# A change to a kernel

A Trainium2 kernel in Tile. Each change is traced through the code before it is run; then its result is given, and at the end why.

## The inputs

From the reference program:

~~~python
D_MODEL = 1024
BATCH = 1
SEQ = 256
DEPTH = 1
MEM_LEN = 256
D_MIX = D_MODEL
DSA_HEADS = 8
DSA_HEAD_DIM = 64
IDX_HEADS = 8
IDX_DIM = 32
TOPK_MAX = 256
Q_BLOCK = 128
GLA_HEADS = 4
GLA_DK = 64
GLA_DV = 128
GLA_GATE_RANK = 16
GLA_GATE_TEMP = 16.0
GLA_CHUNK = 64
ROPE_THETA = 500000.0
ROPE_FRACTION = 4
XATTN_HEADS = 4
XATTN_HEAD_DIM = D_MODEL // XATTN_HEADS
PEER_N_KEYS = 128
PEER_N_EXPERTS = PEER_N_KEYS * PEER_N_KEYS
PEER_HEADS = 8
PEER_D_KEY = 256
PEER_TOPK = 16
PEER_BLOCK = 128
LN_EPS = 1e-5
RMS_EPS = 1e-6
DEEPNORM_ALPHA = (2.0 * DEPTH) ** 0.25
DEEPNORM_BETA = (8.0 * DEPTH) ** -0.25
IN_SPLITS = (
    DSA_HEADS * DSA_HEAD_DIM,
    DSA_HEADS * DSA_HEAD_DIM,
    DSA_HEADS * DSA_HEAD_DIM,
    IDX_HEADS * IDX_DIM,
    IDX_DIM,
    IDX_HEADS,
    GLA_HEADS * GLA_DK,
    GLA_HEADS * GLA_DK,
    GLA_HEADS * GLA_DV,
    GLA_GATE_RANK,
    GLA_HEADS * GLA_DV,
)
IN_WIDTH = sum(IN_SPLITS)
kernel_name = "hybrid_dsa_gla_peer_deepnorm"
~~~

The reference program's inputs, by name, type and shape:

~~~text
x: float32 [1, 256, 1024]
positions: int32 [1, 256]
mem: float32 [1, 256, 1024]
w_in: float32 [1, 1024, 3384]
gla_gate_up: float32 [1, 16, 256]
gla_gate_bias: float32 [1, 256]
gla_norm_g: float32 [1, 128]
w_out: float32 [1, 1024, 1024]
ln_mix_g: float32 [1, 1024]
ln_mix_b: float32 [1, 1024]
xattn_w_q: float32 [1, 1024, 1024]
xattn_w_k: float32 [1, 1024, 1024]
xattn_w_v: float32 [1, 1024, 1024]
xattn_w_o: float32 [1, 1024, 1024]
ln_mem_g: float32 [1, 1024]
ln_mem_b: float32 [1, 1024]
peer_w_query: float32 [1, 1024, 2048]
peer_sub_keys_1: float32 [1, 128, 128]
peer_sub_keys_2: float32 [1, 128, 128]
peer_expert_down: float32 [1, 16384, 1024]
peer_expert_up: float32 [1, 16384, 1024]
ln_ffn_g: float32 [1, 1024]
ln_ffn_b: float32 [1, 1024]
~~~

## The kernel

This version passes the check below. Parts that the changes do not touch are left out, as marked.

~~~python
import itertools
import math
from contextlib import ExitStack
import numpy as np
import concourse.bacc as _bacc
import concourse.bass as bass
import concourse.tile as _tile
from concourse import mybir
from concourse._compat import with_exitstack
from concourse.bass_utils import run_bass_kernel_spmd
FT = mybir.dt.float32
FR = mybir.dt.float32r
BF = mybir.dt.bfloat16
I32 = mybir.dt.int32
U32 = mybir.dt.uint32
AF = mybir.ActivationFunctionType
OP = mybir.AluOpType
AX = mybir.AxisListType
PSUM = bass.MemoryType.PSUM
S, DM = 256, 1024
CD = 640
CH, CG = CD // 2, DM - CD
NEG = -1.0e30
GONE = -3.0e38
QP = 0
ND = 18
UGB = 4
KV = (3, 5, 7, 8, 9)
KL = 1
UM = (3, 2, 4)
ALPHA = 2.0 ** 0.25
MAGIC = 12582912.0
TWO_PI_1 = 6.28125
# ... lines 34 to 36 left out
PI_LIM = 3.1415925
@with_exitstack
def kernel_body(ctx: ExitStack, tc, I, out):
    nc = tc.nc
    vec, act, pe, gp = nc.vector, nc.scalar, nc.tensor, nc.gpsimd
    ctxA, ctxB, ctxP, ctxH = [ExitStack() for _ in range(4)]
    consts = ctx.enter_context(tc.tile_pool(name="consts", bufs=1))
    keep = ctx.enter_context(tc.tile_pool(name="keep", bufs=2))
    gath = ctx.enter_context(tc.tile_pool(name="gath", bufs=5))
    ugat = ctx.enter_context(tc.tile_pool(name="ugat", bufs=3))
    wpool = ctxA.enter_context(tc.tile_pool(name="wpool", bufs=3))
    pers = ctxA.enter_context(tc.tile_pool(name="pers", bufs=1))
    work = ctxA.enter_context(tc.tile_pool(name="work", bufs=1))
    small = ctxA.enter_context(tc.tile_pool(name="small", bufs=2))
    pmm = ctxP.enter_context(tc.tile_pool(name="pmm", bufs=4, space=PSUM))
    psm = ctxP.enter_context(tc.tile_pool(name="psm", bufs=4, space=PSUM))
    def mmt(name="mm"):
        return pmm.tile([128, 512], FT, tag="mm", name=name)
    def smt(name="sm"):
        return psm.tile([128, 512], FT, tag="sm", name=name)
    def load(pool, name, shape, dt=FT, src=None, tag=None, eng=None):
        t = pool.tile(shape, dt, name=name, tag=tag or name)
        (eng or nc.sync).dma_start(out=t, in_=I[name] if src is None else src)
        return t
    def bcast_row(ap, n):
        return bass.AP(tensor=ap.tensor, offset=ap.offset, ap=[[0, 128], [1, n]])
    def wget(nm):
        if nm in first:
            return first.pop(nm)
        src = I[nm]
        t = wpool.tile([128, 8, 256], FT, tag="w", name="w")
        nc.sync.dma_start(out=t[:, :, :src.shape[2]], in_=src)
        return t
    xT = wpool.tile([128, 8, S], FT, tag="w", name="xT")
    w0 = wpool.tile([128, 8, 256], FT, tag="w", name="w0")
    for k in range(2):
        nc.sync.dma_start(out=xT[:, 4 * k:4 * k + 4], in_=I["xT"][:, 4 * k:4 * k + 4])
        nc.sync.dma_start(out=w0[:, 4 * k:4 * k + 4], in_=I["w0a"][:, 4 * k:4 * k + 4])
    first = {}
    first.update(w0a=w0, w0b=wget("w0b"))
    freq = load(pers, "freq", [128, 12])
    ident = load(consts, "ident", [128, 128])
    causn = load(pers, "causn", [128, 128])
    gup = load(pers, "gup", [16, 256])
    gbias = load(pers, "gbias", [128, 2])
    rst = load(pers, "rst", [128, 256])
    gmask = load(pers, "gmask", [128, 128], I32)
    ng = load(pers, "ng", [128, 128], src=bcast_row(I["ng"], 128))
    iot = load(consts, "iot", [128, 128])
    keysT = load(pers, "keysT", [128, 2, 128])
    kiT = pers.tile([128, S], FT, name="kiT")
    kT = pers.tile([128, 4, S], FT, name="kT")
    vD = pers.tile([128, 2, 512], FT, name="vD")
    xkT = pers.tile([128, 8, 256], FT, name="xkT")
    xv = pers.tile([128, 2, DM], FT, name="xv")
    attnz = pers.tile([128, 4, 128], FT, name="attnz")
    gp.memset(attnz, 0.0)
    state = [pers.tile([128, 2, 128], FT, name="st%d" % i) for i in range(3)]
    def rsqrt(dst, src, eps, n, small):
        a = small.tile([128, n], FT, tag="rsa%d" % n, name="rsa")
        y = small.tile([128, n], FT, tag="rsy%d" % n, name="rsy")
        t = small.tile([128, n], FT, tag="rst%d" % n, name="rst_")
        vec.tensor_scalar(a, src, float(eps), None, op0=OP.add)
        yi, ai = y.bitcast(I32), a.bitcast(I32)
        vec.tensor_scalar(yi, ai, 1, None, op0=OP.arith_shift_right)
        vec.tensor_scalar(yi, yi, -1, 0x5F3759DF, op0=OP.mult, op1=OP.add)
        for it in range(3):
            if n == 1:
                vec.scalar_tensor_tensor(t, y, a, y, op0=OP.mult, op1=OP.mult)
            else:
                vec.tensor_mul(t, y, y)
                vec.tensor_mul(t, t, a)
            vec.tensor_scalar(t, t, -0.5, 1.5, op0=OP.mult, op1=OP.add)
            vec.tensor_mul(dst if it == 2 else y, y, t)
    def norm_rows(row):
        gb = wpool.tile([128, 2, DM], FT, tag="w", name="ln")
        for i in range(2):
            nc.sync.dma_start(out=gb[:, i], in_=bcast_row(I["lnr"][row + i:row + i + 1, :], DM))
        return gb[:, 0], gb[:, 1]
    def layer_norm(r, gb, dst, small):
        st = small.tile([128, 2, 6], FT, tag="bn", name="bn")
        for i in range(2):
            vec.bn_stats(out=st[:, i], in_=r[:, i * 512:(i + 1) * 512])
        mv = small.tile([128, 2], FT, tag="mv", name="mv")
        vec.bn_aggr(out=mv, in_=st)
        rs = small.tile([128, 1], FT, tag="rs", name="rs")
        rsqrt(rs, mv[:, 1:2], 1e-5, 1, small)
        for i in range(2):
            js = slice(i * 512, (i + 1) * 512)
            vec.scalar_tensor_tensor(r[:, js], r[:, js], mv[:, 0:1], gb[0][:, js], op0=OP.subtract, op1=OP.mult)
            vec.scalar_tensor_tensor(dst[:, js], r[:, js], rs, gb[1][:, js], op0=OP.mult, op1=OP.add)
    def rotary(x, half, cs, sn, n):
        x1, x2 = x[:, :, 0:half], x[:, :, half:2 * half]
        cb = cs[:, None, :].to_broadcast([128, n, half])
        sb = sn[:, None, :].to_broadcast([128, n, half])
        t = [work.tile([128, n, half], FT, tag="ro%d%d" % (half, i), name="ro") for i in range(4)]
        vec.tensor_mul(t[0], x1, cb)
        vec.tensor_mul(t[1], x2, sb)
        vec.tensor_mul(t[2], x2, cb)
        vec.tensor_mul(t[3], x1, sb)
        vec.tensor_sub(x1, t[0], t[1])
        vec.tensor_add(x2, t[2], t[3])
    def softmax_rows(ps, scale, nh, nk, bias, p, h0, step=1):
        pv = ps[:, :nh * nk].rearrange("p (h s) -> p h s", h=nh)
        mx = small.tile([128, nh], FT, tag="mx%d" % nh, name="mx")
        nm = small.tile([128, nh], FT, tag="nm%d" % nh, name="nm")
        sm = small.tile([128, nh], FT, tag="sm%d" % nh, name="sm")
        if bias is not None:
            lm = work.tile([128, nh, nk], FT, tag="lm", name="lm")
            vec.tensor_tensor(lm, pv, bias[:, None, :nk].to_broadcast([128, nh, nk]), op=OP.add)
        else:
            lm = pv
        vec.tensor_reduce(out=mx, in_=lm, axis=AX.X, op=OP.max)
        vec.tensor_scalar(nm, mx, -scale, None, op0=OP.mult)
        for h in range(nh):
            act.activation(p[:, h0 + h * step, :nk], lm[:, h, :], AF.Exp, scale=scale, bias=nm[:, h:h + 1],
                           accum_out=sm[:, h:h + 1])
        vec.reciprocal(sm, sm)
        for h in range(nh):
            vec.tensor_scalar(p[:, h0 + h * step, :nk], p[:, h0 + h * step, :nk], sm[:, h:h + 1], None, op0=OP.mult)
    def split(src, n):
        hi = gath.tile([128, 4, n], FR, tag="gd", name="whi")
        lo = gath.tile([128, 4, n], FR, tag="gd", name="wlo")
        act.activation(hi, src, AF.Copy)
        vec.tensor_sub(lo, src, hi.bitcast(FT))
        return hi, lo
    def pair(name):
        return [wpool.tile([128, 8, S], FR, tag="sp", name=name + h, bufs=4) for h in "hl"]
    def split_to(x, cs, ts, src):
        act.activation(x[0][:, cs, ts], src, AF.Copy)
        vec.tensor_sub(x[1][:, cs, ts], src, x[0][:, cs, ts].bitcast(FT))
    def parts(a, b):
        return ((a[0], b[0]), (a[0], b[1]), (a[1], b[0]))
    def proj(xP, nms, ps):
        o = 0
        for nm in nms:
            w = wget(nm)
            n = I[nm].shape[2]
            for k in range(2):
                wp = split(w[:, 4 * k:4 * k + 4, :n], n)
                for b in range(2):
                    for c in range(4):
                        for m, (l, r) in enumerate(parts(xP, wp)):
                            pe.matmul(ps[b][:, o:o + n], lhsT=l[:, 4 * k + c, b * 128:(b + 1) * 128], rhs=r[:, c, :],
                                      start=(k == 0 and c == 0 and m == 0), stop=(k == 1 and c == 3 and m == 2))
            o += n
    def projT(nm, xP, ps):
        w = wget(nm)
        for k in range(2):
            wp = split(w[:, 4 * k:4 * k + 4, :], 256)
            products_T(wp[0], wp[1], xP, ps, k)
    def products_T(hi, lo, xP, ps, k):
        for e in range(2):
            for c in range(4):
                for m, (l, r) in enumerate(parts((hi, lo), xP)):
                    pe.matmul(ps[e][:, 0:S], lhsT=l[:, c, e * 128:(e + 1) * 128], rhs=r[:, 4 * k + c, :],
                              start=(k == 0 and c == 0 and m == 0), stop=(k == 1 and c == 3 and m == 2))
    def transpose8(src, x, b):
        for g in range(2):
            p = smt("tp")
            for i in range(4):
                c = 4 * g + i
                pe.transpose(p[:, i * 128:(i + 1) * 128], src[:, c * 128:(c + 1) * 128], ident)
            split_to(x, slice(4 * g, 4 * g + 4), TS[b], p.rearrange("p (c t) -> p c t", c=4))
    TS = [slice(0, 128), slice(128, 256)]
    B2 = range(2)
    def rr(*gens):
        gens = list(gens)
        while gens:
            for g in list(gens):
                if next(g, "end") == "end":
                    gens.remove(g)
            yield
    def two(fn):
        return rr(fn(0), fn(1))
    H2, PK = {}, {}
    V = [dict(), dict()]
    def angles(b):
        pos = load(small, "positions", [128, 1], I32, src=I["positions"][TS[b], :])
        cs = work.tile([128, 12], FT, tag="cs", name="cs", bufs=2)
        sn = work.tile([128, 12], FT, tag="sn", name="sn", bufs=2)
        pf = small.tile([128, 1], FT, tag="pf", name="pf")
        an = small.tile([128, 12], FT, tag="an", name="an")
        kk = small.tile([128, 12], FT, tag="kk", name="kk")
        vec.tensor_copy(pf, pos)
        vec.tensor_scalar(an, freq, pf, None, op0=OP.mult)
        vec.tensor_scalar(kk, an, 1.0 / (2.0 * math.pi), MAGIC, op0=OP.mult, op1=OP.add)
        vec.tensor_scalar(kk, kk, MAGIC, None, op0=OP.subtract)
        for cc in (TWO_PI_1, TWO_PI_2, TWO_PI_3):
            vec.scalar_tensor_tensor(an, kk, -cc, an, op0=OP.mult, op1=OP.add)
        vec.tensor_scalar(an, an, PI_LIM, -PI_LIM, op0=OP.min, op1=OP.max)
        act.activation(sn, an, AF.Sin)
        vec.scalar_tensor_tensor(an, an, -1.0, an, op0=OP.mult, op1=OP.max)
        vec.tensor_scalar(an, an, -1.0, math.pi / 2, op0=OP.mult, op1=OP.add)
        act.activation(cs, an, AF.Sin)
        V[b]["cs"], V[b]["sn"] = cs, sn
    def proj_in(nms, name, shape, n, bufs=2):
        ps = [mmt() for _ in B2]
        proj(xP, nms, ps)
        for b in B2:
            t = V[b][name]
            act.activation(t, ps[b][:, :n] if len(t.shape) == 2 else
                           ps[b][:, :n].rearrange("p (h d) -> p h d", d=t.shape[2]), AF.Copy)
    def index_keys(b):
        qi, ts = V[b]["qi"], TS[b]
        rotary(qi[:, :288].rearrange("p (h d) -> p h d", d=32), 4, V[b]["cs"][:, 8:12], V[b]["sn"][:, 8:12], 9)
        k4 = work.tile([128, 4, 32], FT, tag="k4", name="k4")
        vec.tensor_copy(k4, qi[:, None, 256:288].to_broadcast([128, 4, 32]))
        pt = smt("tp")
# ... lines 246 to 249 left out
        qiT = V[b]["qiT"] = work.tile([128, 2, 128], FT, tag="qiT", name="qiT", bufs=2)
        vec.tensor_copy(qiT, pt[:, 0:256].rearrange("p (a t) -> p a t", a=2))
        vec.tensor_copy(kiT[:, ts], pt[:, 256:384])
        glr = V[b]["glr"] = small.tile([16, 128], FT, tag="glr", name="glr")
        vec.tensor_copy(glr, pt[:16, 384:512])
    def index_select(b):
        ts, nk = TS[b], 128 * (b + 1)
        qiT, qi = V[b]["qiT"], V[b]["qi"]
        wi = small.tile([128, 8], FT, tag="wi", name="wi")
        vec.tensor_scalar(wi, qi[:, 288:296], 8 ** -0.5, None, op0=OP.mult)
        sc = V[b]["sc"] = work.tile([128, 256], FT, tag="sc", name="sc", bufs=2)
        for g in range(4):
# ... lines 262 to 266 left out
            rl = work.tile([128, 2, 256], FT, tag="rl", name="rl", bufs=2)
# ... lines 268 to 278 left out
        m8 = small.tile([128, 8], FT, tag="m8", name="m8")
# ... lines 280 to 288 left out
    def sparse_attention(b):
# ... lines 290 to 292 left out
        qT = work.tile([128, 4, 128], FT, tag="qT", name="qT", bufs=2)
        for i, dst in ((0, qT), (1, kT[:, :, ts])):
# ... lines 295 to 300 left out
        for gg in range(2):
            pp = work.tile([128, 4, 256], FT, tag="pp", name="pp", bufs=3)
# ... lines 303 to 311 left out
            for g in range(2):
# ... lines 313 to 317 left out
                pT = work.tile([128, 2, 2, 128], FT, tag="pT", name="pT", bufs=2)
# ... lines 319 to 328 left out
    def linear_attention(b):
        ts = TS[b]
        glr, gqk, gr, gv = V[b]["glr"], gqkT[:, :, ts], V[b]["gr"], V[b]["gv"]
# ... lines 332 to 335 left out
        gl = [work.tile([128, 4, 256], FT, tag="pp", name="gl", bufs=3) for _ in range(2)]
# ... lines 337 to 342 left out
        act.activation(za, za, AF.Exp, scale=-1.0)
        act.activation(za, za, AF.Ln, bias=1.0)
        vec.scalar_tensor_tensor(z, z, 0.0, za, op0=OP.min, op1=OP.subtract)
        bc = col(2).rearrange("p (a b c) -> p a b c", a=2, b=2)
        vec.tensor_tensor_scan(col(2), rst, col(0), 0.0, op0=OP.mult, op1=OP.add)
        bl = small.tile([128, 2, 2], FT, tag="bl", name="bl")
        vec.tensor_scalar(bl, bc[:, :, :, 63], 1.0 / 16, None, op0=OP.mult)
        dec = small.tile([128, 2, 2], FT, tag="dec", name="dec")
        act.activation(dec, bl, AF.Exp)
        e1, e2, e3 = [col(k).rearrange("p (a b c) -> p a b c", a=2, b=2) for k in (3, 4, 5)]
        act.activation(e1, bc, AF.Exp, scale=1.0 / 16)
        act.activation(e2, bc, AF.Exp, scale=-1.0 / 16)
# ... lines 355 to 359 left out
        qd = work.tile([128, 2, 128], FT, tag="qd", name="qd", bufs=2)
# ... lines 361 to 376 left out
        ket = work.tile([128, 2, 128], FT, tag="ket", name="ket")
# ... lines 378 to 415 left out
        sq = work.tile([128, 4, 128], FT, tag="rl", name="sq", bufs=2)
        ms = small.tile([128, 4], FT, tag="ms", name="ms")
# ... lines 418 to 420 left out
        rt = small.tile([128, 4], FT, tag="rr", name="rr")
        rsqrt(rt, ms, 1e-6, 4, small)
        yield
        yg = work.tile([128, 512], FT, tag="lm", name="yg")
# ... lines 425 to 427 left out
        sg = work.tile([128, 512], FT, tag="rl", name="sg", bufs=2)
        act.activation(sg, gr, AF.Exp, scale=-1.0)
        vec.tensor_scalar(sg, sg, 1.0, None, op0=OP.add)
# ... lines 431 to 433 left out
        pt = smt("tp")
# ... lines 435 to 438 left out
    def memory_keys():
# ... lines 440 to 449 left out
        for i in range(4):
# ... lines 451 to 454 left out
            yield
    def residual(xP_, nm, src, dst):
        for i in range(2):
            ps = [mmt() for _ in B2]
            proj(xP_, ["%s%d" % (nm, 2 * i), "%s%d" % (nm, 2 * i + 1)], ps)
            cs = slice(i * 512, (i + 1) * 512)
            for b in B2:
                vec.scalar_tensor_tensor(dst[b][:, cs], src[b][:, cs], ALPHA, ps[b], op0=OP.mult, op1=OP.add)
    def memory_attention(b):
        ts = TS[b]
        px = [None, None]
        for i in range(2):
            px[i] = work.tile([128, 4, 256], FT, tag="pp", name="px", bufs=3)
# ... lines 468 to 480 left out
            pT = work.tile([128, 2, 2, 128], FT, tag="pT", name="pT", bufs=2)
# ... lines 482 to 492 left out
    def pick(b, h0, n):
        ei, gt, sel = PK[b]["ei"], PK[b]["gt"], PK[b]["sel"]
        hs = slice(h0 * 16, (h0 + n) * 16)
        v = small.tile([128, n, 2, 16], FT, tag="v16", name="v16")
        ix = small.tile([128, n, 2, 16], U32, tag="i16", name="i16")
        ixf = small.tile([128, n, 2, 16], BF, tag="i16f", name="i16f")
        rows = [(S12[b, h0 + i][:, e, :], v[:, i, e, :], ix[:, i, e, :]) for i in range(n) for e in range(2)]
        yield from best16(rows, 3)
        act.copy(ixf, ix)
        cd = work.tile([128, n, 16, 16], FT, tag="lm", name="cd", bufs=1)
        for i in range(n):
            vec.tensor_tensor(cd[:, i], v[:, i, 0, :, None].to_broadcast([128, 16, 16]),
                              v[:, i, 1, None, :].to_broadcast([128, 16, 16]), op=OP.add)
        yield
        tv = small.tile([128, n, 16], FT, tag="tv", name="tv")
        tp = small.tile([128, n, 16], U32, tag="tpi", name="tpi")
        yield from best16([(cd[:, i].rearrange("p a b -> p (a b)"), tv[:, i], tp[:, i]) for i in range(n)], 2)
        ab = small.tile([128, 2, n * 16], U32, tag="ab", name="ab")
        abf = small.tile([128, 2, n * 16], BF, tag="abf", name="abf")
        tpf = tp.rearrange("p n r -> p (n r)")
        vec.tensor_scalar(ab[:, 0, :], tpf, 4, None, op0=OP.logical_shift_right)
        vec.tensor_scalar(ab[:, 1, :], tpf, 15, None, op0=OP.bitwise_and)
        act.copy(abf, ab)
        ohs = [work.tile([128, n, 16, 16], BF, tag="rl", name="oh", bufs=2) for _ in range(2)]
        for e in range(2):
            vec.tensor_tensor(ohs[e].rearrange("p n r c -> p (n r) c"),
                              abf[:, e, :, None].to_broadcast([128, n * 16, 16]),
                              iob[:, None, :].to_broadcast([128, n * 16, 16]), op=OP.is_equal)
            yield
        for e in range(2):
            for i in range(n):
                vec.tensor_tensor(ohs[e][:, i], ohs[e][:, i], ixf[:, i, e, None, :].to_broadcast([128, 16, 16]),
                                  op=OP.mult)
            yield
        for e in range(2):
            vec.tensor_reduce(out=sel[:, e, hs], in_=ohs[e].rearrange("p n r c -> p (n r) c"), axis=AX.X, op=OP.add)
            yield
        vec.scalar_tensor_tensor(ei[:, hs], sel[:, 0, hs], 128.0, sel[:, 1, hs], op0=OP.mult, op1=OP.add)
        nmx = small.tile([128, n], FT, tag="nmx", name="nmx")
        sm = small.tile([128, n], FT, tag="gsm", name="gsm")
        act.mul(nmx, tv[:, :, 0], -1.0)
        for i in range(n):
            h = h0 + i
            act.activation(gt[:, h * 16:(h + 1) * 16], tv[:, i], AF.Exp, bias=nmx[:, i:i + 1], accum_out=sm[:, i:i + 1])
        vec.reciprocal(sm, sm)
        gh = gt[:, hs].rearrange("p (n r) -> p n r", n=n)
        vec.tensor_tensor(gh, gh, sm[:, :, None].to_broadcast([128, n, 16]), op=OP.mult)
    def best16(rows, every):
        n = 0
        for k in range(2):
            ks = slice(8 * k, 8 * k + 8)
            for what in range(3 - k):
                for s, v, i in rows:
                    if what == 0:
                        vec.max(out=v[:, ks], in_=s)
                    elif what == 1:
                        vec.max_index(out=i[:, ks], in_max=v[:, ks], in_values=s)
                    else:
                        vec.match_replace(out=s, in_to_replace=v[:, ks], in_values=s, imm_value=GONE)
                    n += 1
                    if n % every == 0:
                        yield
    def picked(b):
        pt = smt("tp")
        for e in range(2):
            pe.transpose(pt[:, e * 128:(e + 1) * 128], PK[b]["sel"][:, e, :], ident)
        ixT = PK[b]["ixT"] = keep.tile([128, 128], FT, tag="ixT", name="ixT")
        nix = PK[b]["nix"] = keep.tile([128, 128], FT, tag="nix", name="nix")
        act.copy(ixT, pt[:, 0:128])
        act.mul(nix, pt[:, 128:256], -1.0)
    def take(g, n):
        for _ in range(n):
            next(g, None)
    def drain(*gens):
        for g in gens:
            for _ in g:
                pass
    xP = pair("xP")
    for k in range(2):
        split_to(xP, slice(4 * k, 4 * k + 4), slice(None), xT[:, 4 * k:4 * k + 4])
    for b in B2:
        V[b]["qi"] = work.tile([128, 312], FT, tag="qi", name="qi", bufs=2)
        V[b]["qk"] = work.tile([128, 16, 64], FT, tag="r1", name="qk", bufs=2)
        V[b]["gr"] = work.tile([128, 512], FT, tag="gr", name="gr", bufs=2)
        V[b]["gv"] = work.tile([128, 512], FT, tag="gv", name="gv", bufs=2)
        V[b]["v"] = vD[:, b, :]
        V[b]["q"], V[b]["k"] = V[b]["qk"][:, 0:8, :], V[b]["qk"][:, 8:16, :]
    proj_in(["w0a", "w0b"], "qi", None, 312)
    for b in B2:
        angles(b)
        index_keys(b)
    gqkT = work.tile([128, 4, S], FT, tag="gqk", name="gqkT")
    def proj_gqk():
        for i, nm in enumerate(("w4a", "w4b")):
            ps = [mmt(), mmt()]
            projT(nm, xP, ps)
            for e in range(2):
                act.copy(gqkT[:, 2 * i + e, :], ps[e][:, 0:S])
    sel2 = two(index_select)
    att = two(sparse_attention)
    gla = itertools.chain(linear_attention(0), linear_attention(1))
    proj_in(["w1a", "w1b"], "q", None, 512)
    take(sel2, 1)
    proj_in(["w2a", "w2b"], "k", None, 512)
    take(sel2, 1)
    proj_gqk()
    proj_in(["w3a", "w3b"], "v", None, 512)
    drain(sel2)
    xb = [load(work, "x", [128, DM], src=I["x"][TS[b], :], tag="xb%d" % b) for b in B2]
    yP = pair("yP")
    take(att, 1)
    proj_in(["w6a", "w6b"], "gv", None, 512)
    take(att, 1)
    proj_in(["w5a", "w5b"], "gr", None, 512)
    mk = memory_keys()
    for i in range(12):
        take(att, 1)
        take(gla, 1)
        take(mk, i in KV)
    drain(att, gla)
    r1 = [work.tile([128, DM], FT, tag="r1", name="r1", bufs=2) for _ in B2]
    gb = norm_rows(0)
    residual(yP, "wo", xb, r1)
    h1 = [work.tile([128, DM], FT, tag="xb%d" % b, name="h1") for b in B2]
    hP = pair("hP")
    take(mk, KL)
    for b in B2:
        layer_norm(r1[b], gb, h1[b], small)
        transpose8(h1[b], hP, b)
        take(mk, 1)
    drain(mk)
    xqT = wpool.tile([128, 8, S], FT, tag="sp", name="xqT", bufs=4)
    for i in range(4):
        ps = [mmt(), mmt()]
        projT("xq%d" % i, hP, ps)
        for e in range(2):
            act.copy(xqT[:, 2 * i + e, :], ps[e][:, 0:S])
    oP = pair("oP")
    drain(two(memory_attention))
    r2 = [work.tile([128, DM], FT, tag="r1", name="r2", bufs=2) for _ in B2]
    gb = norm_rows(2)
    residual(oP, "xo", h1, r2)
    h2P = pair("h2P")
    for b in B2:
        H2[b] = keep.tile([128, DM], FT, tag="h2", name="h2")
        layer_norm(r2[b], gb, H2[b], small)
        transpose8(H2[b], h2P, b)
    ctxP.close()
    pacc = ctx.enter_context(tc.tile_pool(name="pacc", bufs=1, space=PSUM))
    pwb = ctx.enter_context(tc.tile_pool(name="pwb", bufs=3, space=PSUM))
    ph2 = ctxH.enter_context(tc.tile_pool(name="ph2", bufs=1, space=PSUM))
    pmm = ctxP.enter_context(tc.tile_pool(name="pqm", bufs=2, space=PSUM))
    psm = pwb
    for b in B2:
        PK[b] = dict(ei=keep.tile([128, 128], I32, tag="ei", name="ei"),
                     gt=keep.tile([128, 128], FT, tag="gt", name="gt"),
                     wt=keep.tile([128, 128], FT, tag="wt", name="wt"),
                     dots=keep.tile([128, 128], FT, tag="dots", name="dots"),
                     sel=work.tile([128, 2, 128], FT, tag="qi", name="sel", bufs=2))
    S12 = {}
    s1b = [[work.tile([128, 4, 2, 128], FT, tag=t, name="s1b", bufs=n) for t, n in (("pp", 3), u)]
           for u in (("xb0", 1), ("xb1", 1))]
    def query(h):
        ps = [mmt(), mmt()]
        w = wget("pq%d" % h)
        for k in range(2):
            wp = wpool.tile([128, 2, 4, 256], FR, tag="sp", name="wp", bufs=4)
            act.activation(wp[:, 0], w[:, 4 * k:4 * k + 4], AF.Copy)
            (gp if 1 <= h <= QP else vec).tensor_sub(wp[:, 1], w[:, 4 * k:4 * k + 4], wp[:, 0].bitcast(FT))
            products_T(wp[:, 0], wp[:, 1], h2P, ps, k)
        pqT = work.tile([128, 2, S], FT, tag="gr", name="pqT", bufs=2)
        for e in range(2):
            act.copy(pqT[:, e, :], ps[e][:, 0:S])
        for b in B2:
            p = smt("ks")
            for e in range(2):
                pe.matmul(p[:, e * 128:(e + 1) * 128], lhsT=pqT[:, e, TS[b]], rhs=keysT[:, e, :],
                          start=True, stop=True)
            S12[b, h] = s1b[b][h // 4][:, h % 4]
            act.copy(S12[b, h], p[:, 0:256].rearrange("p (e n) -> p e n", e=2))
    junk = consts.tile([128, DM], BF, name="junk")
    def down(b):
        ei, dots, wt, gt = [PK[b][k] for k in ("ei", "dots", "wt", "gt")]
        hp = ph2.tile([128, DM], FT, tag="h2p", name="h2p")
        for c in range(2):
            act.copy(hp[:, c * 512:(c + 1) * 512], H2[b][:, c * 512:(c + 1) * 512])
        for k in range(128):
            g = gath.tile([128, DM], FT, tag="gd", name="gd")
            gp.indirect_dma_start(out=g, out_offset=None, in_=I["dn"],
                                  in_offset=bass.IndirectOffsetOnAxis(ap=ei[:, k:k + 1], axis=0))
            vec.tensor_tensor_reduce(out=junk, in0=g, in1=hp, scale=1.0, scalar=0.0, op0=OP.mult, op1=OP.add,
                                     accum_out=dots[:, k:k + 1])
            if k % 16 == 15:
                hs = slice(k - 15, k + 1)
                act.activation(wt[:, hs], dots[:, hs], AF.Gelu)
                vec.tensor_mul(wt[:, hs], wt[:, hs], gt[:, hs])
            yield
    def up_row(b, k, pool):
        g = pool.tile([128, CG], FT, tag="gu", name="gu")
        gp.indirect_dma_start(out=g, out_offset=None, in_=I["upg"],
                              in_offset=bass.IndirectOffsetOnAxis(ap=PK[b]["ei"][:, k:k + 1], axis=0))
        return g
    yg0 = pacc.tile([128, CG], FT, name="yg0")
    def up_rows_pe(b):
        for k in range(128):
            g = up_row(b, k, ugat)
            d = ugat.tile([128, 128], FT, tag="dg", name="dg")
            act.activation(d, ident, AF.Copy, scale=PK[b]["wt"][:, k:k + 1])
            pe.matmul(yg0, lhsT=d, rhs=g, start=(k == 0), stop=(k == 127))
            yield
    gd0, gd1, gu0 = down(0), down(1), up_rows_pe(0)
    iob = small.tile([128, 16], BF, tag="iob", name="iob", bufs=1)
    act.copy(iob, iot[:, 0:16])
    query(0)
    query(1)
    drain(pick(0, 0, 2))
    query(2)
    query(3)
    for i in range(1, 8):
        if i < 3:
            query(2 * i + 2)
            query(2 * i + 3)
        for j, _ in enumerate(pick(i // 4, 2 * (i % 4), 2)):
            take(gd0, j < ND)
            take(gu0, i > 1 and j % UM[0] < UM[1])
        if i == 3:
            picked(0)
    picked(1)
    drain(gd0)
    ctxP.close()
    ctxA.close()
    big = ctxB.enter_context(tc.tile_pool(name="big", bufs=1))
    ust = ctxB.enter_context(tc.tile_pool(name="ust", bufs=2))
    ugb = ctxB.enter_context(tc.tile_pool(name="ugb", bufs=UGB))
    sml = ctxB.enter_context(tc.tile_pool(name="sml", bufs=3))
    W = big.tile([128, 128, S], FT, name="W")
    yg1 = big.tile([128, CG], FT, name="yg1")
    def second_keys(b, g):
        nix = PK[b]["nix"]
        o = W[:, :, b * 128 + 4 * g:b * 128 + 4 * g + 4]
        for j in range(4):
            t = 4 * g + j
            act.activation(o[:, :, j], iot, AF.Abs, bias=nix[:, t:t + 1])
        act.activation(o, o, AF.Relu, scale=-1.0, bias=1.0)
    def weights(b):
        ixT = PK[b]["ixT"]
        pt = smt("tr")
        pe.transpose(pt[:, 0:128], PK[b]["wt"], ident)
        wT = sml.tile([128, 128], FT, tag="wT", name="wT", bufs=1)
        vec.tensor_copy(wT, pt[:, 0:128])
        yield
        for t0 in range(0, 128, 4):
            p = smt("wb")
            if b == 0:
                second_keys(0, t0 // 4)
            for j in range(4):
                t = t0 + j
                a = sml.tile([128, 128], FT, tag="oa", name="oa", bufs=6)
                vec.tensor_scalar(a, iot, ixT[:, t:t + 1], wT[:, t:t + 1], op0=OP.is_equal, op1=OP.mult)
                pe.matmul(p[:, j * 128:(j + 1) * 128], lhsT=W[:, :, b * 128 + t], rhs=a, start=True, stop=True)
            act.activation(W[:, :, b * 128 + t0:b * 128 + t0 + 4], p.rearrange("p (j i) -> p i j", j=4), AF.Copy)
            yield
    def up_rows_dve(b):
        wt = PK[b]["wt"]
        for k in range(128):
            g = up_row(b, k, ugb)
            if k == 0:
                vec.tensor_scalar(yg1, g, wt[:, 0:1], None, op0=OP.mult)
            else:
                vec.scalar_tensor_tensor(yg1, g, wt[:, k:k + 1], yg1, op0=OP.mult, op1=OP.add)
            yield
    gw = weights(0)
    take(gw, 1)
    for k, _ in enumerate(gd1):
        take(gu0, k % UM[2] == 0)
        if k % 4 == 0:
            take(gw, 1)
            second_keys(1, k // 4)
    drain(gw)
    for _ in weights(1):
        take(gu0, 1)
    drain(gu0)
    ctxH.close()
    pyy = ctxB.enter_context(tc.tile_pool(name="pyy", bufs=1, space=PSUM))
    py = [[pyy.tile([128, CH], FT, name="py%d%d" % (b, i)) for i in B2] for b in B2]
    def up_dense():
        for q in range(64):
            wh = ust.tile([128, 2, S], FR, tag="wh", name="wh")
            wl = ust.tile([128, 2, S], FR, tag="wl", name="wl")
            ws = W[:, 2 * q:2 * q + 2, :]
            act.activation(wh, ws, AF.Copy)
            vec.tensor_sub(wl, ws, wh.bitcast(FT))
            for e in range(2):
                u = gath.tile([128, DM], FT, tag="gd", name="u")[:, :CD]
                uh = ust.tile([128, CD], FR, tag="uh", name="uh", bufs=3)
                ul = ust.tile([128, CD], FR, tag="ul", name="ul", bufs=3)
                nc.sync.dma_start(out=u, in_=I["upd"][2 * q + e])
                act.activation(uh, u, AF.Copy)
                vec.tensor_sub(ul, u, uh.bitcast(FT))
                for b in range(2):
                    for i, (l, r) in enumerate(((wh, uh), (wh, ul), (wl, uh))):
                        for c in range(2):
                            pe.matmul(py[b][c], lhsT=l[:, e, TS[b]], rhs=r[:, c * CH:(c + 1) * CH],
                                      start=(q == 0 and e == 0 and i == 0), stop=(q == 63 and e == 1 and i == 2))
            yield
    gr = up_rows_dve(1)
    for _ in up_dense():
        take(gr, 2)
    gb = [gath.tile([128, DM], FT, tag="gd", name="ln") for _ in B2]
    for i in B2:
        nc.scalar.dma_start(out=gb[i], in_=bcast_row(I["lnr"][4 + i:5 + i, :], DM))
    for b in range(2):
        r3 = gath.tile([128, DM], FT, tag="gd", name="r3")
        h2 = H2[b]
        for c in range(2):
            cs = slice(c * CH, (c + 1) * CH)
            vec.scalar_tensor_tensor(r3[:, cs], h2[:, cs], ALPHA, py[b][c], op0=OP.mult, op1=OP.add)
        vec.scalar_tensor_tensor(r3[:, CD:], h2[:, CD:], ALPHA, (yg0, yg1)[b], op0=OP.mult, op1=OP.add)
        layer_norm(r3, gb, r3, sml)
        for i in range(2):
            js = slice(i * 512, (i + 1) * 512)
            nc.sync.dma_start(out=out[b * 128:(b + 1) * 128, js], in_=r3[:, js])
    ctxB.close()
def _chunk(w, cols):
    return np.ascontiguousarray(w[:, cols].reshape(8, 128, -1).transpose(1, 0, 2))
def _consts():
    r = np.arange(128)
    c = {}
    c["ident"] = np.eye(128, dtype=np.float32)
    c["causn"] = np.where(r[None, :] <= r[:, None], 0.0, NEG).astype(np.float32)
    c["gmask"] = ((r[:, None] <= r[None, :]) & (r[:, None] // 64 == r[None, :] // 64)).astype(np.int32)
# ... lines 824 to 828 left out
    c["rst"] = rst
    c["iot"] = np.ascontiguousarray(np.broadcast_to(np.arange(128, dtype=np.float32), (128, 128)))
    return c
def kernel(x, positions, mem, w_in, gla_gate_up, gla_gate_bias, gla_norm_g, w_out,
# ... lines 833 to 835 left out
    A = lambda a: np.ascontiguousarray(np.asarray(a))
    win = A(w_in)[0]
    R = lambda a, b: np.arange(a, b)
    a = dict(_consts())
    a["x"] = A(x)[0]
    a["xT"] = _chunk(a["x"].T, slice(None))
    a["positions"] = A(positions).reshape(S, 1)
    a["memT"] = _chunk(A(mem)[0].T, slice(None))
    a["w0a"] = _chunk(win, R(1536, 1792))
    a["w0b"] = _chunk(win, np.concatenate([R(1792, 1832), R(2856, 2872)]))
# ... lines 846 to 855 left out
    a["ng"] = A(gla_norm_g)
    a["keysT"] = A(np.stack([A(peer_sub_keys_1)[0].T, A(peer_sub_keys_2)[0].T], axis=1))
    a["dn"] = A(peer_expert_down)[0]
    up = A(peer_expert_up)[0]
# ... lines 860 to 863 left out
    I = {n: nc.dram_tensor(n, v.shape, mybir.dt.from_np(v.dtype), kind="ExternalInput").ap() for n, v in a.items()}
    out = nc.dram_tensor("out_0_dram", (S, DM), FT, kind="ExternalOutput").ap()
# ... lines 866 to 870 left out
~~~

## The check

Each version is built for the chip and then run in the instruction-level simulator with its race detector on. The run must end, and the outputs must be finite and agree with the reference within bounds. A version can fail by a data race, a semaphore race, a deadlock, NaN or inf, wrong values, a read of memory that it has not written, or a refusal by the build. The simulator fills memory that was never written with NaN and refuses most reads of bytes that still belong to an earlier tile. Tile gives a tile its slot at its first write; tiles of one tag take their slots in the order in which the code first writes them, while other ready work may be reordered; a deadlock over slots is found when the kernel is built.

## Change 1, to the kernel above

~~~diff
--- before.py
+++ after.py
@@ -18,16 +18,18 @@
 AX = mybir.AxisListType
 PSUM = bass.MemoryType.PSUM
 S, DM = 256, 1024
-CD = 640
+CD = 576
 CH, CG = CD // 2, DM - CD
 NEG = -1.0e30
 GONE = -3.0e38
 QP = 0
 ND = 18
+LAG = 1
 UGB = 4
+NA = 0
 KV = (3, 5, 7, 8, 9)
 KL = 1
-UM = (3, 2, 4)
+UM = (1,1,5)
 ALPHA = 2.0 ** 0.25
 MAGIC = 12582912.0
 TWO_PI_1 = 6.28125
@@ -113,10 +115,11 @@
         for i in range(2):
             nc.sync.dma_start(out=gb[:, i], in_=bcast_row(I["lnr"][row + i:row + i + 1, :], DM))
         return gb[:, 0], gb[:, 1]
-    def layer_norm(r, gb, dst, small):
-        st = small.tile([128, 2, 6], FT, tag="bn", name="bn")
-        for i in range(2):
-            vec.bn_stats(out=st[:, i], in_=r[:, i * 512:(i + 1) * 512])
+    def layer_norm(r, gb, dst, small, ends=(0, 512, DM)):
+        n = len(ends) - 1
+        st = small.tile([128, n, 6], FT, tag="bn%d" % n, name="bn")
+        for i in range(n - 1, -1, -1):
+            vec.bn_stats(out=st[:, i], in_=r[:, ends[i]:ends[i + 1]])
         mv = small.tile([128, 2], FT, tag="mv", name="mv")
         vec.bn_aggr(out=mv, in_=st)
         rs = small.tile([128, 1], FT, tag="rs", name="rs")
@@ -191,13 +194,16 @@
                 for m, (l, r) in enumerate(parts((hi, lo), xP)):
                     pe.matmul(ps[e][:, 0:S], lhsT=l[:, c, e * 128:(e + 1) * 128], rhs=r[:, 4 * k + c, :],
                               start=(k == 0 and c == 0 and m == 0), stop=(k == 1 and c == 3 and m == 2))
-    def transpose8(src, x, b):
+    def transpose8(src, x, b, full=None):
         for g in range(2):
             p = smt("tp")
             for i in range(4):
                 c = 4 * g + i
                 pe.transpose(p[:, i * 128:(i + 1) * 128], src[:, c * 128:(c + 1) * 128], ident)
-            split_to(x, slice(4 * g, 4 * g + 4), TS[b], p.rearrange("p (c t) -> p c t", c=4))
+            pv = p.rearrange("p (c t) -> p c t", c=4)
+            if full is not None:
+                act.copy(full[:, 4 * g:4 * g + 4, :], pv)
+            split_to(x, slice(4 * g, 4 * g + 4), TS[b], pv)
     TS = [slice(0, 128), slice(128, 256)]
     B2 = range(2)
     def rr(*gens):
@@ -559,6 +565,9 @@
         ixT = PK[b]["ixT"] = keep.tile([128, 128], FT, tag="ixT", name="ixT")
         nix = PK[b]["nix"] = keep.tile([128, 128], FT, tag="nix", name="nix")
         act.copy(ixT, pt[:, 0:128])
+        if b == 0:
+            PK[b]["nx1"] = keep.tile([128, 128], FT, tag="nx1", name="nx1", bufs=1)
+            act.mul(PK[b]["nx1"], pt[:, 0:128], -1.0)
         act.mul(nix, pt[:, 128:256], -1.0)
     def take(g, n):
         for _ in range(n):
@@ -633,10 +642,13 @@
     gb = norm_rows(2)
     residual(oP, "xo", h1, r2)
     h2P = pair("h2P")
+    h2T = [None, None]
+    wq0 = wget("pq0")
     for b in B2:
         H2[b] = keep.tile([128, DM], FT, tag="h2", name="h2")
         layer_norm(r2[b], gb, H2[b], small)
-        transpose8(H2[b], h2P, b)
+        h2T[b] = work.tile([128, 8, 128], FT, tag=("gqk", "pp")[b], name="h2T", bufs=(1, 3)[b])
+        transpose8(H2[b], h2P, b, h2T[b])
     ctxP.close()
     pacc = ctx.enter_context(tc.tile_pool(name="pacc", bufs=1, space=PSUM))
     pwb = ctx.enter_context(tc.tile_pool(name="pwb", bufs=3, space=PSUM))
@@ -652,6 +664,21 @@
     S12 = {}
     s1b = [[work.tile([128, 4, 2, 128], FT, tag=t, name="s1b", bufs=n) for t, n in (("pp", 3), u)]
            for u in (("xb0", 1), ("xb1", 1))]
+    def query0(b):
+        ps = smt("q0")
+        for e in range(2):
+            for c in range(8):
+                pe.matmul(ps[:, e * 128:(e + 1) * 128], lhsT=wq0[:, c, e * 128:(e + 1) * 128], rhs=h2T[b][:, c, :],
+                          start=(c == 0), stop=(c == 7))
+        pqT = work.tile([128, 2, 128], FT, tag="gr", name="pqT", bufs=2)
+        act.copy(pqT, ps[:, 0:256].rearrange("p (e t) -> p e t", e=2))
+        key_products(b, 0, pqT)
+    def key_products(b, h, pqT):
+        p = smt("ks")
+        for e in range(2):
+            pe.matmul(p[:, e * 128:(e + 1) * 128], lhsT=pqT[:, e, :], rhs=keysT[:, e, :], start=True, stop=True)
+        S12[b, h] = s1b[b][h // 4][:, h % 4]
+        act.copy(S12[b, h], p[:, 0:256].rearrange("p (e n) -> p e n", e=2))
     def query(h):
         ps = [mmt(), mmt()]
         w = wget("pq%d" % h)
@@ -664,12 +691,7 @@
         for e in range(2):
             act.copy(pqT[:, e, :], ps[e][:, 0:S])
         for b in B2:
-            p = smt("ks")
-            for e in range(2):
-                pe.matmul(p[:, e * 128:(e + 1) * 128], lhsT=pqT[:, e, TS[b]], rhs=keysT[:, e, :],
-                          start=True, stop=True)
-            S12[b, h] = s1b[b][h // 4][:, h % 4]
-            act.copy(S12[b, h], p[:, 0:256].rearrange("p (e n) -> p e n", e=2))
+            key_products(b, h, pqT[:, :, TS[b]])
     junk = consts.tile([128, DM], BF, name="junk")
     def down(b):
         ei, dots, wt, gt = [PK[b][k] for k in ("ei", "dots", "wt", "gt")]
@@ -694,25 +716,29 @@
         return g
     yg0 = pacc.tile([128, CG], FT, name="yg0")
     def up_rows_pe(b):
-        for k in range(128):
-            g = up_row(b, k, ugat)
-            d = ugat.tile([128, 128], FT, tag="dg", name="dg")
-            act.activation(d, ident, AF.Copy, scale=PK[b]["wt"][:, k:k + 1])
-            pe.matmul(yg0, lhsT=d, rhs=g, start=(k == 0), stop=(k == 127))
+        rows = []
+        for k in range(128 + LAG):
+            if k < 128:
+                rows.append(up_row(b, k, ugat))
+            if k >= LAG:
+                j = k - LAG
+                d = ugat.tile([128, 128], FT, tag="dg", name="dg")
+                act.activation(d, ident, AF.Copy, scale=PK[b]["wt"][:, j:j + 1])
+                pe.matmul(yg0, lhsT=d, rhs=rows[j], start=(j == 0), stop=(j == 127))
             yield
     gd0, gd1, gu0 = down(0), down(1), up_rows_pe(0)
     iob = small.tile([128, 16], BF, tag="iob", name="iob", bufs=1)
     act.copy(iob, iot[:, 0:16])
-    query(0)
-    query(1)
-    drain(pick(0, 0, 2))
-    query(2)
-    query(3)
-    for i in range(1, 8):
-        if i < 3:
-            query(2 * i + 2)
-            query(2 * i + 3)
-        for j, _ in enumerate(pick(i // 4, 2 * (i % 4), 2)):
+    query0(0)
+    drain(pick(0, 0, 1))
+    query0(1)
+    todo = ((0, 1, 2), (0, 3, 2), (0, 5, 2), (0, 7, 1), (1, 0, 2), (1, 2, 2), (1, 4, 2), (1, 6, 2))
+    nq = 1
+    for i, (b, h, n) in enumerate(todo):
+        for nq in range(nq, min(8, 2 * i + 4)):
+            query(nq)
+        nq = min(8, 2 * i + 4)
+        for j, _ in enumerate(pick(b, h, n)):
             take(gd0, j < ND)
             take(gu0, i > 1 and j % UM[0] < UM[1])
         if i == 3:
@@ -740,18 +766,29 @@
         pe.transpose(pt[:, 0:128], PK[b]["wt"], ident)
         wT = sml.tile([128, 128], FT, tag="wT", name="wT", bufs=1)
         vec.tensor_copy(wT, pt[:, 0:128])
-        yield
-        for t0 in range(0, 128, 4):
-            p = smt("wb")
-            if b == 0:
-                second_keys(0, t0 // 4)
-            for j in range(4):
-                t = t0 + j
-                a = sml.tile([128, 128], FT, tag="oa", name="oa", bufs=6)
-                vec.tensor_scalar(a, iot, ixT[:, t:t + 1], wT[:, t:t + 1], op0=OP.is_equal, op1=OP.mult)
-                pe.matmul(p[:, j * 128:(j + 1) * 128], lhsT=W[:, :, b * 128 + t], rhs=a, start=True, stop=True)
-            act.activation(W[:, :, b * 128 + t0:b * 128 + t0 + 4], p.rearrange("p (j i) -> p i j", j=4), AF.Copy)
-            yield
+        if b == 0:
+            for g in range(2):
+                second_keys(0, g)
+        ps = {}
+        for g in range(33):
+            if b == 0 and g < 30:
+                second_keys(0, g + 2)
+            if g < 32:
+                ps[g] = smt("wb")
+                for j in range(4):
+                    t = 4 * g + j
+                    a = sml.tile([128, 128], FT, tag="oa", name="oa", bufs=6)
+                    if b == 0 and j < NA:
+                        act.activation(a, iot, AF.Abs, bias=PK[b]["nx1"][:, t:t + 1])
+                        act.activation(a, a, AF.Relu, scale=-1.0, bias=1.0)
+                        act.activation(a, a, AF.Copy, scale=wT[:, t:t + 1])
+                    else:
+                        vec.tensor_scalar(a, iot, ixT[:, t:t + 1], wT[:, t:t + 1], op0=OP.is_equal, op1=OP.mult)
+                    pe.matmul(ps[g][:, j * 128:(j + 1) * 128], lhsT=W[:, :, b * 128 + t], rhs=a, start=True, stop=True)
+                    yield
+            if g:
+                t0 = b * 128 + 4 * (g - 1)
+                act.activation(W[:, :, t0:t0 + 4], ps[g - 1].rearrange("p (j i) -> p i j", j=4), AF.Copy)
     def up_rows_dve(b):
         wt = PK[b]["wt"]
         for k in range(128):
@@ -762,21 +799,26 @@
                 vec.scalar_tensor_tensor(yg1, g, wt[:, k:k + 1], yg1, op0=OP.mult, op1=OP.add)
             yield
     gw = weights(0)
-    take(gw, 1)
     for k, _ in enumerate(gd1):
         take(gu0, k % UM[2] == 0)
-        if k % 4 == 0:
-            take(gw, 1)
+        take(gw, 1)
+        if k % 4 == 2:
             second_keys(1, k // 4)
     drain(gw)
-    for _ in weights(1):
-        take(gu0, 1)
+    for k, _ in enumerate(weights(1)):
+        pass
     drain(gu0)
     ctxH.close()
     pyy = ctxB.enter_context(tc.tile_pool(name="pyy", bufs=1, space=PSUM))
     py = [[pyy.tile([128, CH], FT, name="py%d%d" % (b, i)) for i in B2] for b in B2]
+    def up_products(b, q, e, wh, wl, uh, ul):
+        for i, (l, r) in enumerate(((wh, uh), (wh, ul), (wl, uh))):
+            for c in range(2):
+                pe.matmul(py[b][c], lhsT=l[:, e, TS[b]], rhs=r[:, c * CH:(c + 1) * CH],
+                          start=(q == 0 and e == 0 and i == 0), stop=(q == 63 and e == 1 and i == 2))
     def up_dense():
         for q in range(64):
+            us = []
             wh = ust.tile([128, 2, S], FR, tag="wh", name="wh")
             wl = ust.tile([128, 2, S], FR, tag="wl", name="wl")
             ws = W[:, 2 * q:2 * q + 2, :]
@@ -789,11 +831,14 @@
                 nc.sync.dma_start(out=u, in_=I["upd"][2 * q + e])
                 act.activation(uh, u, AF.Copy)
                 vec.tensor_sub(ul, u, uh.bitcast(FT))
-                for b in range(2):
-                    for i, (l, r) in enumerate(((wh, uh), (wh, ul), (wl, uh))):
-                        for c in range(2):
-                            pe.matmul(py[b][c], lhsT=l[:, e, TS[b]], rhs=r[:, c * CH:(c + 1) * CH],
-                                      start=(q == 0 and e == 0 and i == 0), stop=(q == 63 and e == 1 and i == 2))
+                us.append((uh, ul))
+                if q < 63:
+                    for b in B2:
+                        up_products(b, q, e, wh, wl, *us[e])
+            if q == 63:
+                for b in B2:
+                    for e in B2:
+                        up_products(b, q, e, wh, wl, *us[e])
             yield
     gr = up_rows_dve(1)
     for _ in up_dense():
@@ -801,17 +846,16 @@
     gb = [gath.tile([128, DM], FT, tag="gd", name="ln") for _ in B2]
     for i in B2:
         nc.scalar.dma_start(out=gb[i], in_=bcast_row(I["lnr"][4 + i:5 + i, :], DM))
-    for b in range(2):
-        r3 = gath.tile([128, DM], FT, tag="gd", name="r3")
-        h2 = H2[b]
+    r3 = [gath.tile([128, DM], FT, tag="gd", name="r3") for _ in B2]
+    for b in B2:
+        vec.scalar_tensor_tensor(r3[b][:, CD:], H2[b][:, CD:], ALPHA, (yg0, yg1)[b], op0=OP.mult, op1=OP.add)
         for c in range(2):
             cs = slice(c * CH, (c + 1) * CH)
-            vec.scalar_tensor_tensor(r3[:, cs], h2[:, cs], ALPHA, py[b][c], op0=OP.mult, op1=OP.add)
-        vec.scalar_tensor_tensor(r3[:, CD:], h2[:, CD:], ALPHA, (yg0, yg1)[b], op0=OP.mult, op1=OP.add)
-        layer_norm(r3, gb, r3, sml)
+            vec.scalar_tensor_tensor(r3[b][:, cs], H2[b][:, cs], ALPHA, py[b][c], op0=OP.mult, op1=OP.add)
+        layer_norm(r3[b], gb, r3[b], sml, (0, CH, CD, DM))
         for i in range(2):
             js = slice(i * 512, (i + 1) * 512)
-            nc.sync.dma_start(out=out[b * 128:(b + 1) * 128, js], in_=r3[:, js])
+            nc.sync.dma_start(out=out[b * 128:(b + 1) * 128, js], in_=r3[b][:, js])
     ctxB.close()
 def _chunk(w, cols):
     return np.ascontiguousarray(w[:, cols].reshape(8, 128, -1).transpose(1, 0, 2))
~~~

### Trace

1. The diff, hunk by hunk.
 - Constants: `CD` 640 to 576, so `CH` is 288 and `CG` 448. `LAG = 1` and `NA = 0` are new, and `UM` becomes (1,1,5). This touches `gu`, `yg0`, `yg1`, `py`, `uh`, `ul`.
 - `layer_norm`: takes `ends`, with tag `bn2` or `bn3`.
 - `transpose8`: optional fp32 copy into `full`.
 - `picked`: new `nx1` tile in `keep`.
 - `wq0 = wget("pq0")` early, with `h2T` in tags `gqk` and `pp`.
 - `query0`, `key_products`: head 0 in plain fp32, one PSUM tile per token block.
 - `up_rows_pe`: the matmul trails the gather by one row.
 - Schedule: `pick(0, 0, 1)` first, then the `todo` list of picks. `ND` stays 18.
 - `weights`: software pipelined, one yield per token.
 - The `gd1` loop, `up_dense` and the ending are reordered. The final norm uses three statistics segments.

2. Widths. `yg0` is 448 fp32 = 1792 B and each `py` is 288 fp32 = 1152 B, both inside a 2048 B bank. Banks at the end: `pacc` 1, `pwb` 3, `pyy` 4, total 8, after `ctxH.close()` returns `ph2`. The host arrays `upg` and `upd` are built in left-out lines of `kernel`, so their use of `CD` is not visible.

3. Space, late phase, bytes per partition.
 - `consts` 3072, `keep` 8192 + 6144 + 512 = 14848, `gath` 20480, `ugat` 3*(1792+512) = 6912: 45312.
 - `W` 131072 and `yg1` 1792: 178176.
 - `ust` 8192 + 13824: 200192.
 - `ugb` 7168: 207360.
 - `sml` 512 + 3072 + about 768 of padded small tiles: about 211712.
 The Trainium skill's SBUF page gives about 208 KiB usable, which is 212992. It fits by roughly 1.2 KB. In the early phase the growth is 768 (`gu`) + 512 (`nx1`) = 1280 B. The visible tags add up near 211.8 KB, but left-out lines keep that total from being exact.

4. `h2T` and slots. `pp` has 3 slots: `h2T[1]`, `s1b[0][0]`, `s1b[1][0]`. The older `px` tiles are finished before them. `gqk` has one slot, whose earlier holder is the linear attention input. `h2T` is [128,8,128] = 4096 B, the same as `gqkT`. Does a fourth `pp` tile follow? `pick` uses `lm` and `rl`, so none does. `wq0` holds one of three `w` slots and `gb` another until both norms end. `query(1)` comes after `query0(1)`, so no cycle appears.

5. `query0`. `lhsT=wq0[:, c, e*128:...]` is K=128, M=128, and `rhs=h2T[b][:, c, :]` is K=128, N=128, both fp32. The two `e` groups share a bank but run one after the other, so the second `start` clears only the bits of a finished group. `full` is written by `act.copy(full[:, 4 * g:4 * g + 4, :], pv)` for g = 0, 1, which covers all eight chunks. `S12[b, 0]` lands in `s1b[b][0][:, 0]`. Closed.

6. Are all heads queried before they are picked? At i=0, `range(1, 4)` gives queries 1, 2, 3 and the pick takes heads 1, 2. At i=1, queries 4, 5 and heads 3, 4. At i=2, queries 6, 7 and heads 5, 6. At i=3, no query and head 7. `picked(0)` at i=3 follows the last pick of block 0. Block 1 then takes heads 0 to 7 in pairs. Closed.

7. Does `down(0)` stay behind the picks? `down` issues a gather with `ap=ei[:, k:k + 1]` for each take. `pick` writes `ei[:, hs]` only after its last yield. Yields of a two-head pick:
 - first `best16`: 4 rows, (3+2)*4 = 20 operations, one yield per 3: 6.
 - after `cd`: 1, total 7.
 - second `best16`: 2 rows, 10 operations, one yield per 2: 5, total 12.
 - one-hots 2, products 2, reductions 2: total 18.
 The loop does `take(gd0, j < ND)` for j = 0..17, so 18 gathers go in during one such pick.

8. Old schedule: `drain(pick(0, 0, 2))` writes `ei[:, 0:32]`, and the pick at i=1 issues k = 0..17. All 18 indices were written. New schedule: `drain(pick(0, 0, 1))` has hs = 0:16 and writes `ei[:, 0:16]` only. No `gd0` take precedes i=0. The pick (0, 1, 2) at i=0 has hs = 16:48. At j=15, k=15 reads column 15, which is written. At j=16, k=16 reads `ei[:, 16:17]`; at j=17, k=17 reads `ei[:, 17:18]`. The writer of both columns, `vec.scalar_tensor_tensor(ei[:, hs], ...)` for hs = 16:48, comes in the code only after the 18th yield is resumed, which is after both takes.

9. Could another write cover columns 16 and 17 sooner? `ei` comes from `keep.tile([128, 128], I32, tag="ei")`, the first tile of that tag, in a pool opened at the start and never shared. No memset touches it. `picked` writes other tiles. Could scheduling swap the pair? Dependencies follow code order, so the later write is a write after the read and must wait for the gather. The gather therefore takes two columns of row numbers from bytes that nothing has written.

10. Later trips. At i=1, gathers 18..35 against 48 written columns; at i=2, 36..53 against 80. At i=3 the one-head pick yields 3+1+2+6 = 12, so 54..65 against 112. Only the first trip overruns.

11. `gu0` with `UM` (1,1,5): it takes 18 at i=2 (k 0..17), when `gd0` already stands at 36 and `wt[:, 0:32]` exists. It ends at 102 after i=7 with `gd0` finished. `rows` keeps at most two live `gu` tiles of three slots. Closed.

12. `weights`: for b=0, `second_keys(0, g+2)` fills W two groups ahead of the matmuls. The copy of group g-1 follows group g's matmuls, on different columns. Two `ps` tiles live in three slots. `NA = 0` leaves the activation branch dead. 128 yields match the 128 steps of `gd1`, and `drain(gw)` runs the last two copies. For block 1, k%4==2 gives groups 0..31 before `weights(1)`. Closed.

13. `up_dense`: `start` is set only at q=0, e=0, i=0 for each `py`. At q=63 two `uh` and `ul` pairs live in three slots. The ending holds two `gb` and two `r3` in five `gd` slots. The statistics segments are 288, 288 and 448, none above the 512 of the old call. Whether `bn_aggr` weights unequal counts is something the Trainium skill does not say; this stays a lesser doubt.

14. Weighing. The read of `ei[:, 16:18]` before its only writer is certain on every schedule and is met in the middle of the kernel, before the final norm. Its values are row indices, so a poisoned pattern may also show as an index out of bounds, the same class. The tight space sum and unequal `bn_aggr` counts are only possible faults. The forecast is a read of unwritten memory at the gather for k=16.

Verdict before the run: it reads memory that it has not written, or goes out of bounds (chance of passing: 4 in 100).

### Result

The version read memory that it had not written, or went out of bounds.

~~~text
RuntimeError: Attempt to read data for sbuf tensor ei_3208 (id: 400) accessed memory that's uninitialized
~~~

## Trying a fix

Steps 7 to 9 found it: `ei_3208` (id 400) is an `ei` tile whose columns 16 and 17 are gathered before their writer. A repair must cap the gathers during the first `todo` pick at the 16 columns that `pick(0, 0, 1)` wrote; the one-head pick can then stay.

~~~diff
--- before.py
+++ after.py
@@ -740,5 +740,5 @@
         nq = min(8, 2 * i + 4)
         for j, _ in enumerate(pick(b, h, n)):
-            take(gd0, j < ND)
+            take(gd0, j < (ND if i else 16))
             take(gu0, i > 1 and j % UM[0] < UM[1])
         if i == 3:
~~~

The first trip now gathers k = 0..15, all written. Later trips end at 34, 52 and 64, against 48, 80 and 112 columns written when each starts. `gu0` starts with `gd0` at 34, so `wt[:, 0:32]` exists for its 18 steps; `gd0` still reaches 128 in the last pick. No tile grows. What remains is a fault hidden further on, chiefly `bn_aggr` over the unequal segments 288, 288 and 448. Chance of passing: 88 in 100.

The patched version passed the check.

The pass confirms the cure in the build and simulator; the patched version was not run on a chip. The cap of 16 puts each gather behind the write of its index in every trip. It gives up only the overlap of two gathers with the first two-head pick, and the one-head pick stays. The cap is one repair and not, as "must cap" has it, the only one: writing more index columns before that trip would also put the writes before the gathers. No other printed trip overruns. The literal 16 restates the width of `pick(0, 0, 1)` and would have to follow it.

## Why change 1 failed

An index must be written before the gather that reads it, in the order of the code: Tile's dependencies follow that order, so a later write waits for the early read and never feeds it. The rule comes from the code and the message. Before the change `drain(pick(0, 0, 2))` wrote 32 columns first, which covered the 18 gathers of the next trip. By the code a chip is harmed too: stale row numbers give wrong `dots` for two experts of each token of block 0, or an address outside `dn` (not run).

The trace in hindsight. Steps 7 to 9 decided it: 18 yields, 16 written columns, the writer after the last yield. Recounted, they hold, as do the later trips of step 10. The late-phase space total in step 3 recounts to 211712 B; its early total near 211.8 KB was given without a sum and leaned on left-out lines. Step 2 left `upg` and `upd` open for the same reason. The patched version keeps the widths, the pools and the unequal segments of step 13, so space, `upg` and `upd`, and `bn_aggr` hold in the build and simulator. A chip was not run.

To carry over. When a change alters how many columns a generator has written to an index tile, or how many gathers run beside it, count the columns written before each interleaved gather against the column that it reads, above all in the first trip, since the write may stand after the last yield.
